# A change to a kernel

A Trainium2 kernel in raw Bass. Each change is traced through the code before it is run; then its result is given, and at the end why.

## The inputs

From the reference program:

~~~python
D_MODEL = 1024
BATCH = 1
SEQ = 256
DEPTH = 2
D_FF = 2816
EPS = 1e-6
NSA_HEADS = 8
NSA_KV_GROUPS = 2
HEAD_DIM = 64
NSA_WIDTH = NSA_HEADS * HEAD_DIM
KV_WIDTH = NSA_KV_GROUPS * HEAD_DIM
CMP_BLOCK = 32
CMP_STRIDE = 16
CMP_HIDDEN = 128
SLC_BLOCK = 64
RATIO = SLC_BLOCK // CMP_STRIDE
SLC_TOP_N = 16
WINDOW = 512
Q_BLOCK = 128
FORCE_BONUS = 1e4
CONV_WIDTH = 512
CONV_K = 3
IN_SIZES = (NSA_WIDTH, 3 * NSA_HEADS, KV_WIDTH, KV_WIDTH, KV_WIDTH, KV_WIDTH,
            KV_WIDTH, KV_WIDTH, CONV_WIDTH, CONV_WIDTH, CONV_WIDTH)
IN_COLS = sum(IN_SIZES)
IN_SPLITS = tuple(int(s) for s in np.cumsum(IN_SIZES)[:-1])
MIX_OUT = NSA_WIDTH + CONV_WIDTH
RWKV_HEAD = 64
RWKV_HEADS = D_MODEL // RWKV_HEAD
DECAY_LORA = 64
AAA_LORA = 64
GATE_LORA = 128
LNX_EPS = 64e-5
CHUNK = 64
N_MIXERS = 2
FOX_HEADS = 16
FOX_HEAD_DIM = D_MODEL // FOX_HEADS
HGRN_EXPAND = 128
HGRN_HEADS = D_MODEL // HGRN_EXPAND
HGRN_HEAD_DIM = HGRN_EXPAND
N_FOX = (DEPTH + 1) // 2
def setup_inputs(seed=0):
    out = dict(first_inputs(seed))
    for name, value in second_inputs(seed + 1).items():
        if name != "x":
            out[name + "_2"] = value
    return out
def setup_inputs(seed=0):
    import zlib
    import numpy as np
    out = dict(_drawn_inputs(seed))
    spreads = {}
    factors = {'l0_cmp_pe_k': 8.0,
     'l1_w_dec1': 8.0,
     'l1_w_dec2': 8.0,
     'l1_ffn2_post_g': 2.978,
     'hgrn_gnorm_2': 51.713,
     'l1_lnx_b': 2.917}
    for name, (base, spread) in spreads.items():
        noise = np.random.default_rng([zlib.crc32(name.encode()), seed]).standard_normal(out[name].shape)
        drawn = base * np.exp(spread * noise) if base else spread * noise
        out[name] = __import__('jax').numpy.asarray(drawn.astype(out[name].dtype))
    for name, factor in factors.items():
        out[name] = (out[name] * factor).astype(out[name].dtype)
    return out
~~~

## The kernel

This version passes the check below. Parts that the changes do not touch are left out, as marked.

~~~python
from contextlib import ExitStack
import concourse.bass as bass
from concourse import mybir
F32 = mybir.dt.float32
F32R = mybir.dt.float32r
BF16 = mybir.dt.bfloat16
U32 = mybir.dt.uint32
ALU = mybir.AluOpType
ACT = mybir.ActivationFunctionType
AX_X = mybir.AxisListType.X
P = 128
SEQ = 256
D = 1024
KT = D // P
TT = SEQ // P
D_FF = 2816
SLAB = 2048
COLS = SLAB // KT
RING = 3
AHEAD = RING - 1
STEPS = D_FF // COLS
EPS = 1e-6
LNX_EPS = 64e-5
BIG = 1e32
STOP = 10
N_CONSTS = 5
MASKS_MADE = 43
SUBLAYERS = [("ffn", 3 * STEPS, 1), ("nsa", 17, 3), ("ffn", 3 * STEPS, 1), ("ffn", 3 * STEPS, 1), ("rwkv", 16, 3),
# ... lines 29 to 40 left out
COL = {name: KT * i for i, name in enumerate(vector_names())}
N_VEC = KT * len(COL)
CONV_COL = N_VEC
PE_COL = CONV_COL + 16
GNORM_COL = PE_COL + 64
VEC_COLS = GNORM_COL + 1
SMALL, SMALL_COLS = {}, 0
# ... lines 48 to 51 left out
def build(nc, xT_dram, slabs_dram, vec_dram, small_dram, yT_dram, n_slabs):
    ctx = ExitStack()
    with ctx:
        def sb(name, shape, dt=F32):
            return ctx.enter_context(nc.sbuf_tensor(name, shape, dt))
        def sem(name):
            return ctx.enter_context(nc.semaphore(name))
        X = sb("residual", [P, KT, SEQ])
        RAW = sb("slab_raw", [P, RING, SLAB])
        HI = sb("slab_hi", [P, RING, SLAB], F32R)
        LO = sb("slab_lo", [P, RING, SLAB], F32R)
        XH = sb("operand_hi", [P, KT, SEQ], F32R)
        XL = sb("operand_lo", [P, KT, SEQ], F32R)
        MH = sb("mixed_hi", [P, KT, SEQ], F32R)
        ML = sb("mixed_lo", [P, KT, SEQ], F32R)
        SQ = sb("squares", [P, KT, SEQ])
        NS = sb("norm_scratch", [P, 5 * SEQ])
        RSTD, RSTD_POST, STD = (NS[:, SEQ * i:SEQ * (i + 1)] for i in range(3))
        EPSILON = sb("epsilons", [P, 2])
        TABLE = sb("table_preloads", [P, 40])
        VEC = sb("vectors", [P, VEC_COLS])
        SMALLW = sb("small_weights", [P, SMALL_COLS])
        MEAN = sb("mean_matrix", [P, P])
        ZERO = sb("zeros", [P, 512], BF16)
        IDENT = sb("identity", [P, P])
        LMASK = sb("level_masks", [P, 7, 2, P], BF16)
        CARRY = sb("carry", [P, SEQ])
        SCR = sb("stage_scratch", [P, 13100])
        PS = ctx.enter_context(nc.psum_tensor("psum", [P, 8, 512], F32))
        ACC = PS[:, 0:4, :].rearrange("p b (h t) -> p (b h) t", h=2)
        NORMED = SCR[:, 0:1024].rearrange("p (k t) -> p k t", k=4)
        GATE, UP = PS[:, 4, :], PS[:, 5, :]
        MS_PRE, MS_POST = PS[:, 6, 0:SEQ], PS[:, 7, 0:SEQ]
# ... lines 85 to 111 left out
        def m_off(l, side):
            return (1 << l) if side == 0 else 0
        def slab(ring, n):
            return ring[:, n % RING, :].rearrange("p (k n) -> p k n", k=KT)
        def rows(ring, n):
            return ring[:, n % RING, :].rearrange("p (k n) -> p k n", k=2)
        class Order:
            def __init__(self, engine, semaphore):
                self.engine, self.semaphore, self.n = engine, semaphore, 0
            def after(self, instruction):
                self.n += 1
                instruction.then_inc(self.semaphore, 1)
                self.engine.wait_ge(self.semaphore, self.n)
        def split_hi(act, n, i=0):
            act.wait_ge(raw_loaded[n % RING], (i + n // RING) * 16 + 16)
            if n >= RING:
                act.wait_ge(products_done, i * RING + n - RING + 1)
            act.activation(HI[:, n % RING, :], RAW[:, n % RING, :], ACT.Copy).then_inc(hi_ready, 1)
        def split_lo(dve, n, i=0):
            dve.wait_ge(hi_ready, i * RING + n + 1)
            dve.tensor_tensor(LO[:, n % RING, :], RAW[:, n % RING, :], HI[:, n % RING, :].bitcast(F32),
                              ALU.subtract).then_inc(lo_ready, 1)
        def turn_hi(act, n, i=0):
            if n + AHEAD < n_slabs:
                split_hi(act, n + AHEAD, i)
        def turn_lo(dve, n, i=0):
            if n + AHEAD < n_slabs:
                split_lo(dve, n + AHEAD, i)
        def product(pe, out, w, x, start, stop):
            pe.matmul(out, w[0], x[0], start=start, stop=False, skip_group_check=True)
            pe.matmul(out, w[0], x[1], start=False, stop=False, skip_group_check=True)
            return pe.matmul(out, w[1], x[0], start=False, stop=stop, skip_group_check=True)
        def pre_squares(act, s):
            for b in range(4):
                act.wait_ge(x_ready, KT * s + 2 * b + 2)
                act.activation(SQ[:, 2 * b:2 * b + 2, :], X[:, 2 * b:2 * b + 2, :], ACT.Square).then_inc(sq_ready, 1)
# ... lines 148 to 157 left out
        def pre_std(act, s):
            act.wait_ge(ms_ready, s + 1)
            act.activation(STD, MS_PRE, ACT.Sqrt, bias=EPSILON[:, 0:1]).then_inc(std_ready, 1)
        def pre_rstd(dve, s):
            dve.wait_ge(std_ready, s + 1)
            dve.reciprocal(RSTD, STD).then_inc(rstd_ready, 1)
        def preload(act, function):
            preloads[0] += 1
            act.activation(TABLE[:, preloads[0] - 1:preloads[0]], EPSILON[:, 0:1], function)
# ... lines 167 to 175 left out
        def post_mean(pe, s, b):
            pe.wait_ge(ysq_ready, 4 * s + b + 1)
            for k in (2 * b, 2 * b + 1):
                last = pe.matmul(MS_POST, MEAN[:], SQ[:, k, :], start=k == 0, stop=k == KT - 1)
            if b == 3:
                last.then_inc(yms_ready, 1)
        def post_std(act, s):
            act.wait_ge(yms_ready, s + 1)
            act.activation(STD, MS_POST, ACT.Sqrt, bias=EPSILON[:, 0:1]).then_inc(ystd_ready, 1)
# ... lines 185 to 200 left out
        def ffn_lo(dve, op, col, k):
            dve.wait_ge(xh_ready, KT * op + k + 1)
            dve.wait_ge(x_ready, KT * sublayer_of[op] + k + 1)
            dve.scalar_tensor_tensor(XL[:, k, :], X[:, k, :], VEC[:, col + k:col + k + 1], XH[:, k, :].bitcast(F32),
                                     ALU.mult, ALU.subtract).then_inc(xl_ready, 1)
        HH, HL = MH[:, 0:2, :], ML[:, 0:2, :]
        GS, US, SILU, HID = (SCR[:, 512 * i:512 * (i + 1)] for i in range(4))
        RSTD2 = RSTD.unsqueeze(1).to_broadcast([P, 2, SEQ])
        def two(ap):
            return ap.rearrange("p (h t) -> p h t", h=2)
# ... lines 211 to 220 left out
            def gate_turn(n, j, i=0):
                act.wait_ge(gate_taken, j + STEPS * f + 1)
                act.activation(SILU, GS, ACT.Silu).then_inc(silu_ready, 1)
            def hidden_hi(j):
                act.wait_ge(hidden_ready, j + STEPS * f + 1)
                act.activation(HH, two(HID), ACT.Copy).then_inc(hh_ready, 1)
# ... lines 227 to 229 left out
            def step(n, j, i=0):
                turn_hi(act, n, i)
                gate_turn(n, j, i)
                turn_hi(act, n + 1, i)
                turn_hi(act, n + 2, i)
                act.wait_ge(products_done, i * RING + n + 3)
                hidden_hi(j)
# ... lines 237 to 252 left out
            def gate_turn(n, j, i=0):
                dve.wait_ge(products_done, i * RING + n + 1)
                dve.wait_ge(rstd_ready, s + 1)
                dve.tensor_tensor(two(GS), two(GATE), RSTD2, ALU.mult).then_inc(gate_taken, 1)
            def up_turn(n, j, i=0):
                turn_lo(dve, n, i)
                dve.wait_ge(products_done, i * RING + n + 1)
                dve.tensor_tensor(two(US), two(UP), RSTD2, ALU.mult).then_inc(up_taken, 1)
                dve.wait_ge(up_taken, j + STEPS * f + 1)
                dve.wait_ge(silu_ready, j + STEPS * f + 1)
                dve.tensor_tensor(HID, US, SILU, ALU.mult).then_inc(hidden_ready, 1)
            def hidden_lo(j):
                dve.wait_ge(hh_ready, j + STEPS * f + 1)
                dve.tensor_tensor(HL, two(HID), HH.bitcast(F32), ALU.subtract).then_inc(hl_ready, 1)
# ... lines 267 to 269 left out
            def step(n, j, i=0):
                turn_lo(dve, n, i)
                gate_turn(n, j, i)
                up_turn(n + 1, j, i)
                turn_lo(dve, n + 2, i)
                hidden_lo(j)
# ... lines 276 to 280 left out
        def open_outputs(pe, s):
            for b in range(4):
                if b == 0 and s:
                    pe.wait_ge(x_ready, KT * (s + 1))
                pe.matmul(PS[:, b, :], ZERO[:, 0:P], ZERO[:], start=True, stop=False, skip_group_check=True)
        def keep_warm(pe, n):
            for _ in range(n):
                pe.matmul(GATE, ZERO[:, 0:P], ZERO[:], start=True, stop=True, skip_group_check=True)
# ... lines 289 to 317 left out
        def column_products(pe, n, bank, i=0, op=None, x=(XH, XL), tiles=(0, 1)):
            pe.wait_ge(lo_ready, i * RING + n + 1)
            for m in tiles:
                for k in range(KT):
                    if op is not None and m == 0:
                        pe.wait_ge(xl_ready, KT * op + k + 1)
                    w = [slab(r, n)[:, k, m * P:(m + 1) * P] for r in (HI, LO)]
                    last = product(pe, bank[:, m * SEQ:(m + 1) * SEQ], w, (x[0][:, k, :], x[1][:, k, :]), k == 0, k == KT - 1)
            if 1 in tiles:
                last.then_inc(products_done, 1)
# ... lines 328 to 344 left out
        N_H, N_G, HD, N_CMP = 8, 2, 64, 16
        UNITS = [(j, qt, hh) for j in range(4) for qt in range(TT) for hh in range(2)]
        HN = SCR[:, 0:2048].rearrange("p (k t) -> p k t", k=KT)
        QT = SCR[:, 2048:3072].rearrange("p (j t) -> p j t", j=4)
        KTB = SCR[:, 3072:4096].rearrange("p (b g t) -> p b g t", b=2, g=2)
        VB = SCR[:, 4096:4608].rearrange("p (b t c) -> p b t c", b=2, t=2)
        KV2 = SCR[:, 4608:5696].rearrange("p (v g t) -> p v g t", v=2, g=2)
        KV3H, KV3L = (m[:].rearrange("p k t -> p (k t)")[:, 0:1632].rearrange("p (v g t) -> p v g t", v=2, g=3) for m in (MH, ML))
        POSITION = VEC[:, PE_COL:PE_COL + 64].rearrange("p (v n) -> p v n", v=2)
        GELU = SCR[:, 5696:5760].rearrange("p (v n) -> p v n", v=2)
        HB = SCR[:, 5760:5764]
        KC2 = SCR[:, 5764:5796]
        VC = SCR[:, 5796:5924]
        GATES = SCR[:, 5924:5972]
        DIST = SCR[:, 5972:6516].rearrange("p (q s) -> p q s", q=2)
        SB = SCR[:, 6516:7572].rearrange("p (b s) -> p b s", b=2)
        PB = SCR[:, 7572:8628].rearrange("p (b s) -> p b s", b=2)
        MX = SCR[:, 8628:8636].rearrange("p (b s) -> p b s", b=2)
        NM = SCR[:, 8636:8644].rearrange("p (b s) -> p b s", b=2)
        SM = SCR[:, 8644:8652].rearrange("p (b s) -> p b s", b=2)
        RC = SCR[:, 8652:8660].rearrange("p (b s) -> p b s", b=2)
        PTS = SCR[:, 8660:9940].rearrange("p (b s) -> p b s", b=2)
        CC, CU, CB = (SCR[:, 9940 + 512 * i:9940 + 512 * (i + 1)] for i in range(3))
        Z = SCR[:, 11476:11992].rearrange("p (m t) -> p m t", m=2)
        YC = SCR[:, 11992:12504].rearrange("p (m t) -> p m t", m=2)
        DISTI = SCR[:, 12504:13048].bitcast(mybir.dt.int32)
        OUT = PS[:, 6, :].rearrange("p (j t) -> p j t", j=2)
        BANK = [PS[:, 4, :], PS[:, 5, :]]
# ... lines 373 to 382 left out
        def mixer_operand_act(act, mixer, op):
            for k in range(KT):
                act.wait_ge(hn_ready, KT * mixer + k + 1)
                act.activation(XH[:, k, :], HN[:, k, :], ACT.Copy).then_inc(xh_ready, 1)
# ... lines 387 to 396 left out
        def token_products(pe, n, out, cols, x=(XH, XL)):
            for t in range(TT):
                for k in range(KT):
                    w = [slab(r, n)[:, k, cols[0]:cols[1]] for r in (HI, LO)]
                    xt = [y[:, k, t * P:(t + 1) * P] for y in x]
                    last = product(pe, out[t], xt, w, k == 0, k == KT - 1)
            return last
# ... lines 404 to 411 left out
            for qt in range(TT):
                for part, (a, b, base, step) in enumerate([(0, 16, qt * P - 31, -16), (16, 272, qt * P, -1)]):
                    d = DIST[:, qt, a:b]
                    pool.affine_select(out=d, in_=d, compare_op=ALU.is_ge, fill=BIG, base=base,
                                       pattern=[[step, b - a]], channel_multiplier=1).then_inc(pool_order, 1)
            pool.wait_ge(pool_order, 10)
            for qt in range(TT):
                pool.memset(DIST[:, qt, 15:16], BIG)
            pool.memset(KV2[:, :, :, 255:272], 0.0)
            pool.memset(Z[:, :, 0:2], 0.0).then_inc(consts_made, 1)
        def nsa_act(act, order, s, n0, op, col):
            pre_squares(act, s)
            pre_std(act, s)
            mixer_operand_act(act, 0, op)
            for m in (KV3H, KV3L):
                act.activation(m[:, :, 2, 32:272], ZERO[:, 0:480].rearrange("p (v n) -> p v n", v=2), ACT.Copy)
            act.activation(KV3H[:, :, 2, 0:32], POSITION, ACT.Copy).then_inc(xh_ready, KT)
            act.wait_ge(gates_ready, 1)
            act.activation(GATES, PS[:, 7, 0:48], ACT.Sigmoid).then_inc(gates_taken, 1)
            for i in range(2):
                turn_hi(act, n0 + i)
                act.wait_ge(products_done, n0 + i + 1)
                act.activation(QT[:, 2 * i:2 * i + 2, :], two(BANK[i % 2]), ACT.Copy, scale=HD ** -0.5).then_inc(nsa_taken, 1)
            turn_hi(act, n0 + 2)
            act.wait_ge(consts_made, N_CONSTS)
            act.wait_ge(products_done, n0 + 3)
            for v in range(2):
                for g in range(N_G):
                    src = BANK[0][HD * g:HD * g + HD, v * SEQ:(v + 1) * SEQ]
                    act.activation(KV2[0:HD, v, g, 0:SEQ], src, ACT.Copy)
                    last = act.activation(KV2[HD:P, v, g, 0:SEQ - 1], src[:, 1:SEQ], ACT.Copy)
            last.then_inc(nsa_taken, 1)
            act.wait_ge(nsa_taken, 3)
            act.activation(KV3H[:, :, 0:2, :], KV2, ACT.Copy).then_inc(xh_ready, KT)
            for b in range(2):
                turn_hi(act, n0 + 3 + b)
                act.wait_ge(products_done, n0 + 4 + b)
                bank = BANK[(3 + b) % 2]
                for g in range(N_G):
                    for half in range(2):
                        act.activation(KTB[HD * half:HD * half + HD, b, g, :], bank[HD * g:HD * g + HD, 0:SEQ], ACT.Copy)
                act.activation(VB[:, b, :, :], bank[:, SEQ:2 * SEQ].rearrange("p (t c) -> p t c", t=2), ACT.Copy).then_inc(nsa_taken, 1)
            for v in range(2):
                turn_hi(act, n0 + 5 + v)
                act.wait_ge(products_done, n0 + 6 + v)
                bank = BANK[(5 + v) % 2]
                order.after(act.activation(HB[:, 2 * v:2 * v + 2], bank[:, 32:34], ACT.Copy))
                act.activation(GELU[:, v, :], bank[:, 0:32], ACT.Gelu_apprx_tanh, bias=HB[:, 2 * v:2 * v + 1]).then_inc(nsa_taken, 1)
            act.wait_ge(cmp_ready, 1)
            act.activation(KC2, PS[:, 7, 0:32], ACT.Copy)
            act.activation(VC[0:N_CMP, :], PS[0:N_CMP, 7, 64:192], ACT.Copy).then_inc(cmp_taken, 1)
            def conv_take(i):
                act.wait_ge(products_done, n0 + 8 + i)
                if i == 3:
                    act.wait_ge(conv_out, 1)
                act.activation((CC, CU, CB)[i % 3], PS[:, 7, :], ACT.Copy).then_inc(nsa_taken, 1)
            def conv_hi(c):
                act.wait_ge(conv_out, c + 1)
                act.activation(MH[:, 4 + 2 * c:6 + 2 * c, :], two(CB), ACT.Copy).then_inc(convh_ready, 1)
            def exps(u):
                j, qt, hh = UNITS[u]
                nk = P * (qt + 1)
                act.wait_ge(nm_ready, u + 1)
                if u >= 2:
                    act.wait_ge(pt_ready, u - 1)
                for i, (a, b) in enumerate([(0, 16), (16, 16 + nk), (16 + nk, 16 + 2 * nk)]):
                    last = act.activation(PB[:, u % 2, a:b], SB[:, u % 2, a:b], ACT.Exp, bias=NM[:, u % 2, i:i + 1],
                                          accum_out=SM[:, u % 2, i:i + 1])
                last.then_inc(exp_ready, 1)
            def take_pt(u):
                j, qt, hh = UNITS[u]
                nk = P * (qt + 1)
                act.wait_ge(pt_ready, u + 1)
                if u >= 2:
                    act.wait_ge(o_ready, u - 1)
                act.activation(PTS[:, u % 2, 0:nk], PS[:, 4, 0:nk], ACT.Copy)
                act.activation(PTS[0:N_CMP, u % 2, 512:640], PS[0:N_CMP, 4, 256:384], ACT.Copy).then_inc(pt_taken_a, 1)
            def out_hi(j):
                act.wait_ge(o_ready, 4 * j + 4)
                act.activation(MH[:, j, :], OUT[:, j % 2, :], ACT.Copy).then_inc(oh_ready, 1)
            for u in range(16):
                exps(u)
                if u:
                    take_pt(u - 1)
                if u % 4 == 0 and u:
                    out_hi(u // 4 - 1)
                if u in (7, 13):
                    conv_hi(u // 8)
                if u % 2 == 0 and 2 <= u <= 12:
                    conv_take(u // 2 - 1)
                if u % 2 == 0 and u <= 10:
                    turn_hi(act, n0 + 7 + u // 2)
            take_pt(15)
            out_hi(3)
            for i in range(4):
                turn_hi(act, n0 + 13 + i)
            post_squares(act, s, n0 + 17)
            post_std(act, s)
        def nsa_dve(dve, order, s, n0, op, col, post_col):
            pre_rstd(dve, s)
            mixer_norm_dve(dve, s, 0, col, op)
            for i in range(3):
                turn_lo(dve, n0 + i)
            dve.wait_ge(xh_ready, KT * (op + 2))
            dve.tensor_tensor(KV3L[:, :, 2, 0:32], POSITION, KV3H[:, :, 2, 0:32].bitcast(F32), ALU.subtract).then_inc(xl_ready, KT)
            dve.wait_ge(xh_ready, KT * (op + 3))
            dve.tensor_tensor(KV3L[:, :, 0:2, :], KV2, KV3H[:, :, 0:2, :].bitcast(F32), ALU.subtract).then_inc(xl_ready, KT)
            for i in range(3, 7):
                turn_lo(dve, n0 + i)
            def conv(c):
                dve.wait_ge(nsa_taken, 9 + 3 * c)
                if c:
                    dve.wait_ge(convh_ready, 1)
                order.after(dve.tensor_tensor(Z[:, :, 2:258], two(CC), two(CU), ALU.mult))
                for m in range(2):
                    w = [VEC[:, CONV_COL + 4 * tap + 2 * c + m:CONV_COL + 4 * tap + 2 * c + m + 1] for tap in range(4)]
                    order.after(dve.tensor_scalar(YC[:, m, :], Z[:, m, 0:256], w[0], w[3], ALU.mult, ALU.add))
                    order.after(dve.scalar_tensor_tensor(YC[:, m, :], Z[:, m, 1:257], w[1], YC[:, m, :], ALU.mult, ALU.add))
                    order.after(dve.scalar_tensor_tensor(YC[:, m, :], Z[:, m, 2:258], w[2], YC[:, m, :], ALU.mult, ALU.add))
            def conv_gate(c):
                dve.wait_ge(nsa_taken, 10 + 3 * c)
                dve.tensor_tensor(two(CB), two(CB), YC, ALU.mult).then_inc(conv_out, 1)
            def conv_lo(c):
                dve.wait_ge(convh_ready, c + 1)
                dve.tensor_tensor(ML[:, 4 + 2 * c:6 + 2 * c, :], two(CB), MH[:, 4 + 2 * c:6 + 2 * c, :].bitcast(F32),
                                  ALU.subtract).then_inc(convl_ready, 1)
            def bias(u):
                j, qt, hh = UNITS[u]
                nk = P * (qt + 1)
                slope = -2.0 ** -(2 * j + hh + 1)
                dve.wait_ge(scores_ready, u + 1)
                if u >= 2:
                    dve.wait_ge(exp_ready, u - 1)
                bank = 2 * (u % 2)
                dve.scalar_tensor_tensor(SB[:, u % 2, 0:16 + nk], DIST[:, qt, 0:16 + nk], slope, PS[:, bank, 0:16 + nk],
                                         ALU.mult, ALU.add)
                dve.scalar_tensor_tensor(SB[:, u % 2, 16 + nk:16 + 2 * nk], DIST[:, qt, 16:16 + nk], slope,
                                         PS[:, bank + 1, 0:nk], ALU.mult, ALU.add).then_inc(biased, 1)
                dve.wait_ge(biased, u + 1)
                dve.reduce_max(MX[:, u % 2, 0:1], SB[:, u % 2, 0:16], AX_X)
                order.after(dve.reduce_max(MX[:, u % 2, 1:3], SB[:, u % 2, 16:16 + 2 * nk].rearrange("p (b s) -> p b s", b=2), AX_X))
                dve.tensor_scalar(NM[:, u % 2, 0:3], MX[:, u % 2, 0:3], -1e20, -1.0, ALU.max, ALU.mult).then_inc(nm_ready, 1)
            def normalize(u):
                j, qt, hh = UNITS[u]
                nk, h = P * (qt + 1), 2 * j + hh
                dve.wait_ge(exp_ready, u + 1)
                r = RC[:, u % 2, 0:3]
                order.after(dve.tensor_scalar(r, SM[:, u % 2, 0:3], 1e-30, None, ALU.max))
                order.after(dve.reciprocal(r, r))
                order.after(dve.tensor_tensor(r, r, GATES[:, qt * 24 + 3 * h:qt * 24 + 3 * h + 3], ALU.mult))
                for i, (a, b) in enumerate([(0, 16), (16, 16 + nk), (16 + nk, 16 + 2 * nk)]):
                    last = dve.tensor_scalar(PB[:, u % 2, a:b], PB[:, u % 2, a:b], RC[:, u % 2, i:i + 1], None, ALU.mult)
                last.then_inc(prob_ready, 1)
            def take_pt(u):
                j, qt, hh = UNITS[u]
                nk = P * (qt + 1)
                dve.wait_ge(pt_ready, u + 1)
                if u >= 2:
                    dve.wait_ge(o_ready, u - 1)
                dve.tensor_copy(PTS[:, u % 2, 256:256 + nk], PS[:, 5, 0:nk]).then_inc(pt_taken_d, 1)
            def out_lo(j):
                dve.wait_ge(oh_ready, j + 1)
                dve.tensor_tensor(ML[:, j, :], OUT[:, j % 2, :], MH[:, j, :].bitcast(F32), ALU.subtract).then_inc(ol_ready, 1)
            dve.wait_ge(gates_taken, 1)
            bias(0)
            bias(1)
            for u in range(16):
                normalize(u)
                if u + 2 < 16:
                    bias(u + 2)
                if u:
                    take_pt(u - 1)
                if u % 4 == 0 and u:
                    out_lo(u // 4 - 1)
                if u in (5, 11):
                    conv(u // 8)
                if u in (7, 13):
                    conv_gate(u // 8)
                if u in (8, 14):
                    conv_lo(u // 14)
                if u % 2 == 0 and u <= 10:
                    turn_lo(dve, n0 + 7 + u // 2)
            take_pt(15)
            out_lo(3)
            for i in range(4):
                turn_lo(dve, n0 + 13 + i)
            post_add(dve, order, s, post_col)
        def nsa_pe(pe, s, n0, op):
            pre_mean(pe, s, mixer=True)
            pe.wait_ge(small_loaded, 16)
            pe.wait_ge(consts_made, N_CONSTS)
            g_cols = SMALLW[:, SMALL["g"][0]:SMALL["g"][0] + KT * 24].rearrange("p (k n) -> p k n", k=KT)
            if s:
                pe.wait_ge(x_ready, KT * (s + 1))
            for t in range(TT):
                for k in range(KT):
                    pe.wait_ge(hn_ready, k + 1)
                    last = pe.matmul(PS[:, 7, 24 * t:24 * t + 24], HN[:, k, t * P:(t + 1) * P], g_cols[:, k, :],
                                     start=k == 0, stop=k == KT - 1)
            last.then_inc(gates_ready, 1)
            opening_products(pe, n0, op)
            pe.wait_ge(nsa_taken, 1)
            column_products(pe, n0 + 2, BANK[0])
            for b in range(2):
                n, bank = n0 + 3 + b, BANK[(3 + b) % 2]
                pe.wait_ge(nsa_taken, 2 + b)
                pe.wait_ge(lo_ready, n + 1)
                for k in range(KT):
                    product(pe, bank[:, 0:SEQ], [slab(r, n)[:, k, 0:P] for r in (HI, LO)], (XH[:, k, :], XL[:, k, :]),
                            k == 0, k == KT - 1)
                last = token_products(pe, n, [bank[:, SEQ + P * t:SEQ + P * (t + 1)] for t in range(TT)], (P, 2 * P))
                last.then_inc(products_done, 1)
            pe.wait_ge(xl_ready, KT * (op + 3))
            pe.wait_ge(gates_taken, 1)
            for v, name in enumerate(("w2_k", "w2_v")):
                n, bank = n0 + 5 + v, BANK[(5 + v) % 2]
                pe.wait_ge(nsa_taken, 4 + v)
                pe.wait_ge(lo_ready, n + 1)
                w1 = [r[:, n % RING, :].rearrange("p (l n) -> p l n", l=16) for r in (HI, LO)]
                for l in range(16):
                    x = [y[:, v, :, 2 * l:2 * l + 241:16] for y in (KV3H, KV3L)]
                    last = product(pe, bank[:, 0:48].rearrange("p (g n) -> p g n", g=3), [w[:, l, :] for w in w1], x, l == 0, l == 15)
                last.then_inc(products_done, 1)
            for v, name in enumerate(("w2_k", "w2_v")):
                w2 = SMALLW[:, SMALL[name][0]:SMALL[name][0] + 64]
                pe.wait_ge(nsa_taken, 6 + v)
                for g in range(N_G):
                    if v == 0:
                        for half in range(2):
                            pe.matmul(PS[HD * half:HD * half + HD, 7, 16 * g:16 * g + 16], w2, GELU[:, 0, 16 * g:16 * g + 16],
                                      start=True, stop=True)
                    else:
                        last = pe.matmul(PS[0:N_CMP, 7, 64 + 64 * g:128 + 64 * g], GELU[:, 1, 16 * g:16 * g + 16], w2,
                                         start=True, stop=True)
            last.then_inc(cmp_ready, 1)
            pe.wait_ge(nsa_taken, 7)
            pe.wait_ge(cmp_taken, 1)
            def scores(u):
                j, qt, hh = UNITS[u]
                nk, g, a = P * (qt + 1), j // 2, HD * hh
                if u >= 2:
                    pe.wait_ge(biased, u - 1)
                bank = 2 * (u % 2)
                q = QT[a:a + HD, j, qt * P:(qt + 1) * P]
                pe.matmul(PS[:, bank, 0:16], q, KC2[a:a + HD, 16 * g:16 * g + 16], start=True, stop=True)
                pe.matmul(PS[:, bank, 16:16 + nk], q, KTB[a:a + HD, 0, g, 0:nk], start=True, stop=True)
                pe.matmul(PS[:, bank + 1, 0:nk], q, KTB[a:a + HD, 1, g, 0:nk], start=True, stop=True).then_inc(scores_ready, 1)
            def transposes(u):
                j, qt, hh = UNITS[u]
                nk = P * (qt + 1)
                pe.wait_ge(prob_ready, u + 1)
                if u:
                    pe.wait_ge(pt_taken_a, u)
                    pe.wait_ge(pt_taken_d, u)
                for b in range(qt + 1):
                    pe.transpose(PS[:, 4, b * P:(b + 1) * P], PB[:, u % 2, 16 + b * P:16 + (b + 1) * P], IDENT[:])
                    pe.transpose(PS[:, 5, b * P:(b + 1) * P], PB[:, u % 2, 16 + nk + b * P:16 + nk + (b + 1) * P], IDENT[:])
                pe.transpose(PS[0:N_CMP, 4, 256:384], PB[:, u % 2, 0:16], IDENT[:]).then_inc(pt_ready, 1)
            def values(u):
                j, qt, hh = UNITS[u]
                g = j // 2
                pe.wait_ge(pt_taken_a, u + 1)
                pe.wait_ge(pt_taken_d, u + 1)
                if u % 4 == 0 and j:
                    pe.wait_ge(ol_ready, j)
                out = OUT[HD * hh:HD * hh + HD, j % 2, qt * P:(qt + 1) * P]
                pe.matmul(out, VC[0:N_CMP, HD * g:HD * g + HD], PTS[0:N_CMP, u % 2, 512:640], start=True, stop=False)
                for b in range(2):
                    for kb in range(qt + 1):
                        last = pe.matmul(out, VB[:, b, kb, HD * g:HD * g + HD], PTS[:, u % 2, 256 * b + P * kb:256 * b + P * (kb + 1)],
                                         start=False, stop=b == 1 and kb == qt)
                last.then_inc(o_ready, 1)
            scores(0)
            scores(1)
            for u in range(16):
                if u + 2 < 16:
                    scores(u + 2)
                transposes(u)
                if u:
                    values(u - 1)
                if u < 12:
                    if u % 2 == 0 and u:
                        pe.wait_ge(nsa_taken, 7 + u // 2)
                    column_products(pe, n0 + 7 + u // 2, PS[:, 7, :], tiles=(u % 2,))
            values(15)
            pe.wait_ge(biased, 16)
            open_outputs(pe, s)
            pe.wait_ge(convl_ready, 2)
            for i in range(4):
                if i < 2:
                    pe.wait_ge(ol_ready, 2 * i + 2)
                row_products(pe, n0 + 13 + i, MH[:, 2 * i:2 * i + 2, :], ML[:, 2 * i:2 * i + 2, :], end=s if i == 3 else None)
        DECAY = 2.718281828459045 ** -0.5
        NJ, TOPS = KT, 7
        V0 = SCR[:, 0:2048].rearrange("p (c n) -> p c n", c=2)
        XX = SCR[:, 2048:4096].rearrange("p (k t) -> p k t", k=KT)
        XI = [SCR[:, 4096 + 2048 * i:6144 + 2048 * i].rearrange("p (k t) -> p k t", k=KT) for i in range(2)]
        XI.append(SQ)
        RT = SCR[:, 8192:10240].rearrange("p (k t) -> p k t", k=KT)
        KF = SCR[:, 10240:12288].rearrange("p (k t) -> p k t", k=KT)
        WM, AM, GM = SCR[0:64, 12288:12544], SCR[0:64, 12544:12800], SCR[:, 12800:13056]
        RN = SCR[:, 13056:13088]
        OMK = SCR[:, 13088:13096]
        NT4 = SCR[:, 2048:2560].rearrange("p (q n) -> p q n", q=4)
        ODD = [SCR[:, 7424 + 256 * i:7680 + 256 * i] for i in range(3)] + [SQ[:, 6, :], SQ[:, 7, :]]
        ODD.append(SMALLW[:, SMALL["g"][0]:SMALL["g"][0] + 256])
        G3 = [[x.rearrange("p (h n) -> p h n", h=2) for x in xs] for xs in
              ([SCR[:, 2560 + 256 * i:2816 + 256 * i] for i in range(6)], ODD)]
        TIS = [x.rearrange("p (q n) -> p q n", q=4) for x in (SCR[:, 4096:5120], NS[:, 0:1024])]
        NTS = SCR[:, 5120:5632].rearrange("p (c n) -> p c n", c=2)
        KR = [SCR[:, 5632 + 512 * i:6144 + 512 * i].rearrange("p (c w t) -> p c w t", c=2, w=2) for i in range(2)]
        BETA, KH, RK = (SCR[:, 6656 + 256 * i:6912 + 256 * i] for i in range(3))
        S_T, A_T, C_T, D_T, EX, KKN = (SQ[:, i, :] for i in range(6))
        EN, EP = S_T, C_T
        RFREE = SMALLW[:, SMALL["dec1"][0]:SMALL["dec1"][0] + 2048]
        TOK0, RS, U_S, Y_C, YQ, BV, FO = (RFREE[:, 256 * i:256 * (i + 1)] for i in range(7))
        TOKS = [TOK0, NS[:, 1024:1280]]
        ST = RFREE[:, 1792:1920]
        RMN, RVR, RBS, SF = (RFREE[:, 1920 + 8 * i:1928 + 8 * i] for i in range(4))
        HSEL = sb("head_columns", [P, 2])
        MASK2 = sb("strict_inclusive", [P, 2 * P], BF16)
        rk_taken, rk_x, rk_mid, rk_mid_taken = (sem("rwkv_" + x) for x in ("bank_taken", "operand", "lora_mid", "lora_mid_taken"))
        rk_ksq, rk_n2, rk_n2max, rk_n2root, rk_n2done = (sem("rwkv_kk_" + x) for x in ("squares", "sums", "bounded", "root", "norm"))
        class Steps:
            def __init__(self, name, steps):
                self.semaphore, self.steps = sem(name), steps
            def at(self, j, step):
                return len(self.steps) * j + self.steps.index(step) + 1
        levels = [(l, c) for l in range(1, TOPS) for c in range(2)]
        pe_inv = [x + "%d%d" % lc for l in range(1, TOPS) for x, lc in
                  (("nt", (l, 0)), ("nt", (l, 1)), ("tnt", (l, 0)), ("tnt", (l, 1)))]
        ew_pe, ew_act, ew_dve = (Steps("rwkv_factors_" + e, x) for e, x in (
            ("tensor", ["lora", "norm"]), ("scalar", ["sigmoid", "exp"]), ("vector", ["kk", "exponents", "factors"])))
        in_pe = Steps("rwkv_inverse_tensor", ["matrices"] + pe_inv)
        in_act = Steps("rwkv_inverse_scalar", ["identity", "tokens"] + ["nt%d%d" % lc for lc in levels])
        in_dve = Steps("rwkv_inverse_vector", ["first", "masked1", "masked0"] + ["t%d%d" % lc for lc in levels])
        po_pe = Steps("rwkv_output_tensor", ["r0", "u0", "y0", "state", "r1", "u1", "y1", "turned"])
        po_act = Steps("rwkv_output_scalar", ["r0", "u0", "r1", "u1", "std", "hi"])
        po_dve = Steps("rwkv_output_vector", ["state", "variance", "normed", "output", "lo"])
        def rwkv_pool(pool):
            pool.memset(MASK2[:], 1.0).then_inc(pool_order, 1)
            pool.wait_ge(pool_order, 12)
            for w in range(2):
                v = MASK2[:, P * w:P * (w + 1)]
                pool.affine_select(out=v, in_=v, compare_op=ALU.is_ge, fill=0.0, base=w - 1, pattern=[[1, P]],
                                   channel_multiplier=-1).then_inc(consts_made, 1)
        def rwkv_act(act, order, s, n0, op, col):
            pre_squares(act, s)
            pre_std(act, s)
            def operand(i, hi):
                for k in range(KT):
                    act.wait_ge(rk_x, KT * i + k + 1)
                    act.activation(hi[:, k, :], XI[(0, 1, None, None, 2)[i]][:, k, :], ACT.Copy).then_inc(xh_ready, 1)
            def take(i):
                turn_hi(act, n0 + i)
                act.wait_ge(products_done, n0 + i + 1)
                bank = two(BANK[i % 2])
                if i < 8:
                    last = act.activation((RT, KF)[i // 4][:, 2 * (i % 4):2 * (i % 4) + 2, :], bank, ACT.Copy)
                else:
                    last = act.activation(V0[:, :, 256 * (i - 8):256 * (i - 7)], bank, ACT.Copy)
                last.then_inc(rk_taken, 1)
            operand(0, XH)
            operand(1, MH)
            for i in range(4):
# ... lines 777 to 853 left out
            def mix(i, mu, out, tiles=range(KT)):
                for k in tiles:
                    c = COL["mu%d" % mu] + k
                    dve.scalar_tensor_tensor(out[:, k, :], XX[:, k, :], VEC[:, c:c + 1], HN[:, k, :], ALU.mult,
                                             ALU.add).then_inc(rk_x, 1)
            def lo(i, x, hi, out, tiles=range(KT)):
                for k in tiles:
                    dve.wait_ge(xh_ready, KT * (op + i) + k + 1)
                    dve.tensor_tensor(out[:, k, :], x[:, k, :], hi[:, k, :].bitcast(F32), ALU.subtract).then_inc(xl_ready, 1)
# ... lines 863 to 965 left out
                def masked(c, w):
                    out = NT4[:, 2 * c:2 * c + 2, :] if w == 0 else G3[j % 2][2 * (w - 1) + c]
                    mask = MASK2[:, P * (w % 2):P * (w % 2) + P]
                    return dve.tensor_tensor(out, PS[:, 2 * c:2 * c + 2, P * w:P * (w + 1)], mask[:, None, :].to_broadcast([P, 2, P]), ALU.mult)
# ... lines 970 to 1012 left out
            def small(name, m):
                return SMALLW[:, SMALL[name][0]:SMALL[name][0] + KT * m].rearrange("p (k n) -> p k n", k=KT)
            def lora(i, name, m, x, bank):
                w = small(name, m)
                for k in range(KT):
                    pe.wait_ge(rk_x, KT * i + k + 1)
                    last = pe.matmul(PS[0:m, bank, 0:SEQ], w[:, k, :], x[:, k, :], start=k == 0, stop=k == KT - 1)
                last.then_inc(rk_mid, 1)
# ... lines 1021 to 1136 left out
                        pe.matmul(out, rb[:, hh, :], U_S[:, a], start=not c, stop=False, skip_group_check=True)
                        last = pe.matmul(out, rk[:, hh, :], v, start=False, stop=True, skip_group_check=True)
                    last.then_inc(po_pe.semaphore, 1)
                    if c == 0:
                        for hh, a, v in heads:
                            pe.matmul(PS[a, 3, SEQ:SEQ + HD], tok[:, a], U_S[:, a], start=True, stop=False)
                            last = pe.matmul(PS[a, 3, SEQ:SEQ + HD], tok[:, P + HD * hh:P + HD * hh + HD], v, start=False, stop=True)
                        last.then_inc(po_pe.semaphore, 1)
            def turned(j):
                pe.wait_ge(po_dve.semaphore, po_dve.at(j, "normed"))
                for c in range(2):
                    pe.transpose(PS[:, 2, P * c:P * (c + 1)], Y_C[:, P * c:P * (c + 1)], IDENT[:])
                    pe.transpose(PS[:, 2, SEQ + P * c:SEQ + P * (c + 1)], BV[:, P * c:P * (c + 1)], IDENT[:])
                g2 = SMALLW[:, SMALL["g2"][0]:SMALL["g2"][0] + D][:, P * j:P * (j + 1)]
                pe.matmul(PS[:, 3, 0:SEQ], g2, GM, start=True, stop=True).then_inc(po_pe.semaphore, 1)
            factors(0)
            for j in range(NJ):
                inverse(j)
            for c in range(2):
                for step in "ruy":
                    output(NJ - 1, c, step)
            turned(NJ - 1)
            pe.wait_ge(po_dve.semaphore, po_dve.at(NJ - 1, "output"))
            open_outputs(pe, s)
            for i in range(4):
                pe.wait_ge(po_dve.semaphore, po_dve.at(2 * i + 1, "lo"))
                row_products(pe, n0 + 12 + i, MH[:, 2 * i:2 * i + 2, :], ML[:, 2 * i:2 * i + 2, :], end=s if i == 3 else None)
        F_UNITS = [(j, qt, hh) for j in range(8) for qt in range(TT) for hh in range(2)]
        FQ = SCR[:, 2048:4096].rearrange("p (j t) -> p j t", j=8)
        FK = SCR[:, 4096:6144].rearrange("p (j t) -> p j t", j=8)
        FV = SCR[:, 6144:8192].rearrange("p (t c) -> p t c", t=2)
        FS = SCR[:, 8192:8704].rearrange("p (b s) -> p b s", b=2)
        FP = SCR[:, 8704:9216].rearrange("p (b s) -> p b s", b=2)
        FPT = SCR[:, 9216:9728].rearrange("p (b s) -> p b s", b=2)
        FST = SCR[:, 9728:9736].rearrange("p (b s) -> p b s", b=2)
        F_Z, F_L, F_ONES, F_NEGC = (SCR[0:16, 9736 + SEQ * i:9736 + SEQ * (i + 1)] for i in range(4))
        CAUSAL = sb("causal_mask", [P, 2 * P], BF16)
        fox_taken = sem("fox_bank_taken")
        forget_ready, forget_abs, forget_ln, forget_done = (sem("fox_forget_" + x) for x in ("ready", "abs", "ln", "done"))
        fs_ready, fs_taken, fm_ready, fe_ready, fp_ready = (sem("fox_" + x) for x in ("scores", "scores_taken", "max", "exp", "probs"))
        fpt_ready, fpt_taken, fo_ready, foh_ready, fol_ready = (sem("fox_" + x) for x in ("pt", "pt_taken", "out", "out_hi", "out_lo"))
        def fox_pool(pool):
            pool.memset(CAUSAL[:], 0.0).then_inc(pool_order, 1)
            pool.wait_ge(pool_order, 11)
            pool.affine_select(out=CAUSAL[:, P:2 * P], in_=CAUSAL[:, P:2 * P], compare_op=ALU.is_ge, fill=-1e30, base=0,
                               pattern=[[-1, P]], channel_multiplier=1).then_inc(consts_made, 1)
        def fox_act(act, order, s, n0, op, col):
            pre_squares(act, s)
            pre_std(act, s)
            mixer_operand_act(act, 2, op)
            act.wait_ge(forget_abs, 1)
            order.after(act.activation(F_L, F_L, ACT.Exp, scale=-1.0))
            act.activation(F_L, F_L, ACT.Ln, bias=F_ONES[:, 0:1]).then_inc(forget_ln, 1)
            for i in range(12):
                turn_hi(act, n0 + i)
                act.wait_ge(products_done, n0 + i + 1)
                bank = two(BANK[i % 2])
                if i < 4:
                    last = act.activation(FQ[:, 2 * i:2 * i + 2, :], bank, ACT.Copy, scale=HD ** -0.5)
                elif i < 8:
                    last = act.activation(FK[:, 2 * i - 8:2 * i - 6, :], bank, ACT.Copy)
                else:
                    last = act.activation(FV[:, :, 256 * (i - 8):256 * (i - 7)], bank, ACT.Copy)
                last.then_inc(fox_taken, 1)
            def exps(u):
                nk = P * (F_UNITS[u][1] + 1)
                act.wait_ge(fm_ready, u + 1)
                if u >= 2:
                    act.wait_ge(fpt_ready, u - 1)
                act.activation(FP[:, u % 2, 0:nk], FS[:, u % 2, 0:nk], ACT.Exp, bias=FST[:, u % 2, 1:2],
                               accum_out=FST[:, u % 2, 2:3]).then_inc(fe_ready, 1)
            def take_pt(u):
                nk = P * (F_UNITS[u][1] + 1)
                act.wait_ge(fpt_ready, u + 1)
                if u >= 2:
                    act.wait_ge(fo_ready, u - 1)
                act.activation(FPT[:, u % 2, 0:nk], PS[:, 2 + u % 2, 0:nk], ACT.Copy).then_inc(fpt_taken, 1)
            def out_hi(j):
                act.wait_ge(fo_ready, 4 * j + 4)
                act.activation(MH[:, j, :], PS[:, 6 + j % 2, 0:SEQ], ACT.Copy).then_inc(foh_ready, 1)
            for u in range(32):
                exps(u)
                if u:
                    take_pt(u - 1)
                if u % 4 == 1 and u > 4:
                    out_hi(u // 4 - 1)
            take_pt(31)
            out_hi(7)
            for i in range(4):
                turn_hi(act, n0 + 12 + i)
            post_squares(act, s, n0 + 16)
            post_std(act, s)
        def fox_dve(dve, order, s, n0, op, col, post_col):
            pre_rstd(dve, s)
            mixer_norm_dve(dve, s, 2, col, op)
            order.after(dve.memset(F_ONES, 1.0))
            dve.wait_ge(forget_ready, 1)
            order.after(dve.tensor_scalar(F_Z, PS[0:16, 7, 0:SEQ], SMALLW[0:16, SMALL["b_f"][0]:SMALL["b_f"][0] + 1], None, ALU.add))
            dve.scalar_tensor_tensor(F_L, F_Z, -1.0, F_Z, ALU.mult, ALU.max).then_inc(forget_abs, 1)
            dve.wait_ge(forget_ln, 1)
            order.after(dve.scalar_tensor_tensor(F_Z, F_Z, 0.0, F_L, ALU.min, ALU.subtract))
            order.after(dve.tensor_tensor_scan(F_NEGC, F_ONES, F_Z, 0.0, ALU.mult, ALU.add))
            dve.tensor_scalar(F_NEGC, F_NEGC, -1.0, None, ALU.mult).then_inc(forget_done, 1)
            for i in range(12):
                turn_lo(dve, n0 + i)
            def mask(u):
                nk = P * (F_UNITS[u][1] + 1)
                dve.wait_ge(fs_ready, u + 1)
                if u >= 2:
                    dve.wait_ge(fe_ready, u - 1)
                dve.tensor_tensor_reduce(out=FS[:, u % 2, 0:nk], in0=PS[:, u % 2, 0:nk], in1=CAUSAL[:, 2 * P - nk:2 * P],
                                         scale=1.0, scalar=-3e38, op0=ALU.add, op1=ALU.max,
                                         accum_out=FST[:, u % 2, 0:1]).then_inc(fs_taken, 1)
                dve.wait_ge(fs_taken, u + 1)
                dve.tensor_scalar(FST[:, u % 2, 1:2], FST[:, u % 2, 0:1], -1.0, None, ALU.mult).then_inc(fm_ready, 1)
            def normalize(u):
                nk = P * (F_UNITS[u][1] + 1)
                dve.wait_ge(fe_ready, u + 1)
                order.after(dve.reciprocal(FST[:, u % 2, 3:4], FST[:, u % 2, 2:3]))
                dve.tensor_scalar(FP[:, u % 2, 0:nk], FP[:, u % 2, 0:nk], FST[:, u % 2, 3:4], None, ALU.mult).then_inc(fp_ready, 1)
            def out_lo(j):
                dve.wait_ge(foh_ready, j + 1)
                dve.tensor_tensor(ML[:, j, :], PS[:, 6 + j % 2, 0:SEQ], MH[:, j, :].bitcast(F32), ALU.subtract).then_inc(fol_ready, 1)
            mask(0)
            mask(1)
            for u in range(32):
                normalize(u)
                if u + 2 < 32:
                    mask(u + 2)
                if u % 4 == 1 and u > 4:
                    out_lo(u // 4 - 1)
            out_lo(7)
            for i in range(4):
                turn_lo(dve, n0 + 12 + i)
            post_add(dve, order, s, post_col)
        def fox_pe(pe, s, n0, op):
            pre_mean(pe, s, mixer=True)
            f_cols = SMALLW[:, SMALL["f"][0]:SMALL["f"][0] + KT * 16].rearrange("p (k n) -> p k n", k=KT)
            for k in range(KT):
                pe.wait_ge(hn_ready, KT * 2 + k + 1)
                last = pe.matmul(PS[0:16, 7, 0:SEQ], f_cols[:, k, :], HN[:, k, :], start=k == 0, stop=k == KT - 1)
            last.then_inc(forget_ready, 1)
            opening_products(pe, n0, op)
            for i in range(2, 12):
                if i >= 2:
                    pe.wait_ge(fox_taken, i - 1)
                if i < 8:
                    column_products(pe, n0 + i, BANK[i % 2])
                else:
                    pe.wait_ge(lo_ready, n0 + i + 1)
                    out = [BANK[i % 2][:, SEQ * t:SEQ * (t + 1)] for t in range(TT)]
                    token_products(pe, n0 + i, out, (0, COLS)).then_inc(products_done, 1)
            pe.wait_ge(fox_taken, 12)
            pe.wait_ge(forget_done, 1)
            pe.wait_ge(x_ready, KT * (s + 1))
            def scores(u):
                j, qt, hh = F_UNITS[u]
                nk, a, h = P * (qt + 1), HD * hh, 2 * j + hh
                if u >= 2:
                    pe.wait_ge(fs_taken, u - 1)
                out = PS[:, u % 2, 0:nk]
                pe.matmul(out, FQ[a:a + HD, j, qt * P:(qt + 1) * P], FK[a:a + HD, j, 0:nk], start=True, stop=False)
                pe.matmul(out, IDENT[0:16, h:h + 1].to_broadcast([16, P]), F_NEGC[:, 0:nk], start=False, stop=True).then_inc(fs_ready, 1)
            def transposes(u):
                qt = F_UNITS[u][1]
                pe.wait_ge(fp_ready, u + 1)
                if u >= 2:
                    pe.wait_ge(fpt_taken, u - 1)
                for b in range(qt + 1):
                    last = pe.transpose(PS[:, 2 + u % 2, b * P:(b + 1) * P], FP[:, u % 2, b * P:(b + 1) * P], IDENT[:])
                last.then_inc(fpt_ready, 1)
            def values(u):
                j, qt, hh = F_UNITS[u]
                h = 2 * j + hh
                pe.wait_ge(fpt_taken, u + 1)
                if u % 4 == 0 and j >= 2:
                    pe.wait_ge(fol_ready, j - 1)
                out = PS[HD * hh:HD * hh + HD, 6 + j % 2, qt * P:(qt + 1) * P]
                for b in range(qt + 1):
                    last = pe.matmul(out, FV[:, b, HD * h:HD * h + HD], FPT[:, u % 2, P * b:P * (b + 1)], start=b == 0, stop=b == qt)
                last.then_inc(fo_ready, 1)
            scores(0)
            scores(1)
            for u in range(32):
# ... lines 1321 to 1323 left out
                if u:
                    values(u - 1)
            values(31)
            pe.wait_ge(fs_taken, 32)
            pe.wait_ge(fpt_taken, 32)
# ... lines 1329 to 1332 left out
        LEVELS = [0] + [1 << i for i in range(8)]
        GH = D // P
        WB = [SCR[:, 2048 * i:2048 * (i + 1)] for i in range(2)]
        GQ, GK, GB, GV = (SCR[:, 4096 + 2048 * i:6144 + 2048 * i] for i in range(4))
        FREE = SMALL["dec1"][0]
        GA = SMALLW[:, FREE:FREE + 2048]
        GX = SMALLW[:, FREE + 2048:FREE + 3072]
        GR = SMALLW[:, FREE + 4224:FREE + 4240]
        LB = SMALLW[:, FREE + 4240:FREE + 4304].rearrange("p (a k) -> p a k", a=8)
        G_SILU = SQ[:].rearrange("p k t -> p (k t)")
# ... lines 1343 to 1440 left out
            def factors(l):
                m = LEVELS[l]
                dve.wait_ge(wx_ready, l)
                w, q, k = (x.rearrange("p (b h x) -> p b h x", h=2, x=m) for x in (WB[l % 2], GQ, GK))
                dve.tensor_tensor(w[:, :, 1, :], w[:, :, 1, :], q[:, :, 1, :], ALU.mult)
                dve.tensor_tensor(w[:, :, 0, :], w[:, :, 0, :], k[:, :, 0, :], ALU.mult).then_inc(w_ready, 1)
# ... lines 1447 to 1660 left out
def kernel(**inputs):
# ... lines 1662 to 1666 left out
    def columns(w):
        for c in range(0, w.shape[1], COLS):
            slabs.append(w[:, c:c + COLS].reshape(KT, P, COLS).transpose(1, 0, 2).reshape(P, SLAB))
    def row_blocks(w):
        for r in range(0, w.shape[0], 2 * P):
            slabs.append(w[r:r + 2 * P].reshape(2, P, D).transpose(1, 0, 2).reshape(P, SLAB))
    def ffn(gate, up, down):
        for j in range(STEPS + 1):
            if j < STEPS:
                columns(gate[:, COLS * j:COLS * (j + 1)])
                columns(up[:, COLS * j:COLS * (j + 1)])
            if j:
                row_blocks(down[COLS * (j - 1):COLS * j])
    def named_ffn(name):
        ffn(a[name + "_w_gate"], a[name + "_w_up"], a[name + "_w_down"])
# ... lines 1682 to 1712 left out
    def vector(name):
        if name.startswith("gain"):
            return a["norm_gains_2"][int(name[4]), int(name[5])]
        if name.startswith("mu"):
            return a["l1_mu"][int(name[2])]
        if name.startswith("lb"):
            return a["hgrn_lb_table_2"][int(name[2])]
        return a[name]
# ... lines 1721 to 1728 left out
    def put(name, w):
        c, n = SMALL[name]
        small[:w.shape[0], c:c + n] = w
    def tiled(w):
        return w.reshape(KT, P, -1).transpose(1, 0, 2).reshape(P, -1)
# ... lines 1734 to 1746 left out
    args = [nc.dram_tensor("in_" + name, v.shape, F32, kind="ExternalInput").ap() for name, v in arrays.items()]
    args.append(nc.dram_tensor("out_yT", (D, SEQ), F32, kind="ExternalOutput").ap())
# ... lines 1749 to 1752 left out
~~~

## The check

Each version is built for the chip and then run in the instruction-level simulator with its race detector on. The run must end, and the outputs must be finite and agree with the reference within bounds. A version can fail by a data race, a semaphore race, a deadlock, NaN or inf, wrong values, a read of memory that it has not written, or a refusal by the build. The simulator fills memory that was never written with NaN and refuses most reads of bytes that still belong to an earlier tile.

## Change 1, to the kernel above

~~~diff
--- before.py
+++ after.py
@@ -489,10 +489,12 @@
             def out_hi(j):
                 act.wait_ge(o_ready, 4 * j + 4)
                 act.activation(MH[:, j, :], OUT[:, j % 2, :], ACT.Copy).then_inc(oh_ready, 1)
+            exps(0)
             for u in range(16):
-                exps(u)
                 if u:
                     take_pt(u - 1)
+                if u + 1 < 16:
+                    exps(u + 1)
                 if u % 4 == 0 and u:
                     out_hi(u // 4 - 1)
                 if u in (7, 13):
@@ -576,11 +578,11 @@
             bias(0)
             bias(1)
             for u in range(16):
+                if u:
+                    take_pt(u - 1)
                 normalize(u)
                 if u + 2 < 16:
                     bias(u + 2)
-                if u:
-                    take_pt(u - 1)
                 if u % 4 == 0 and u:
                     out_lo(u // 4 - 1)
                 if u in (5, 11):
@@ -687,12 +689,12 @@
                 if u + 2 < 16:
                     scores(u + 2)
                 transposes(u)
-                if u:
-                    values(u - 1)
                 if u < 12:
                     if u % 2 == 0 and u:
                         pe.wait_ge(nsa_taken, 7 + u // 2)
                     column_products(pe, n0 + 7 + u // 2, PS[:, 7, :], tiles=(u % 2,))
+                if u:
+                    values(u - 1)
             values(15)
             pe.wait_ge(biased, 16)
             open_outputs(pe, s)
@@ -1214,10 +1216,12 @@
             def out_hi(j):
                 act.wait_ge(fo_ready, 4 * j + 4)
                 act.activation(MH[:, j, :], PS[:, 6 + j % 2, 0:SEQ], ACT.Copy).then_inc(foh_ready, 1)
+            exps(0)
             for u in range(32):
-                exps(u)
                 if u:
                     take_pt(u - 1)
+                if u + 1 < 32:
+                    exps(u + 1)
                 if u % 4 == 1 and u > 4:
                     out_hi(u // 4 - 1)
             take_pt(31)
~~~

### Trace

1. Hunks in order.
   - nsa_act: `exps(0)` is hoisted. Each trip u then runs `take_pt(u - 1)`, `exps(u + 1)`, `out_hi`, `conv_hi`, `conv_take`, `turn_hi`. Touches PB, SB, NM, SM, PTS, PSUM bank 4, exp_ready, pt_taken_a.
   - nsa_dve: `take_pt(u - 1)` moves ahead of `normalize(u)` and `bias(u + 2)`. Touches PTS columns 256 on, PSUM bank 5, pt_taken_d.
   - nsa_pe: `values(u - 1)` moves behind `pe.wait_ge(nsa_taken, 7 + u // 2)` and `column_products`. Touches bank 6, bank 7, o_ready, products_done.
   - fox_act: the same hoist for fox. Touches FP, FS, FST, FPT, fe_ready, fpt_taken.

2. nsa_act: does `exps(u + 1)` overwrite PB or SM while still in use? For u = 1, `exps(2)` writes PB slot 0 after `act.wait_ge(pt_ready, u - 1)` with its argument 2, so pt_ready >= 1. That increment rides on the last transpose of unit 0, which reads slot 0. Transposes(0) followed prob_ready 1, which is after normalize(0) read SM slot 0. The slots are safe. NM slot 0 is written by bias(2), which waits exp_ready 1, so exps(0) has already read it.

3. nsa_dve: can `take_pt(0)` at u = 1 wait on something DVE itself has yet to do? It needs pt_ready 1, hence prob_ready 1 from normalize(0) in trip 0. PE's scores(3) comes ahead of transposes(1), not of transposes(0), and scores(2) needs only biased 1. For u = 3, take_pt(2) needs pt_ready 3 (prob_ready 3 from trip 2) and o_ready 1. No wait there points at later DVE work.

4. Counting nsa_taken, all increments printed in nsa_act: the QT pair gives 2, KV2 gives 3, the two b trips give 5, the two GELU trips give 7. conv_take(0) in trip u = 2 gives 8, and conv_take(1) in trip u = 4 gives 9.

5. PE first trips.
   - u = 0: scores(2), transposes(0), column_products(n0+7, tile 0), with no nsa_taken wait.
   - u = 1: scores(3), transposes(1), tile 1 and products_done n0+8, then values(0), o_ready 1.
   - u = 2: transposes(2), wait nsa_taken 8. ACT trip 2 is take_pt(1), exps(3), conv_take(0). take_pt(1) needs pt_ready 2. exps(3) needs nm_ready 4, given by bias(3) in DVE trip 1. There is no `out_hi`, because `u % 4 == 0` fails. conv_take(0) needs products_done n0+8, already given. So 8 arrives, and values(1) follows, o_ready 2.
   - u = 3: transposes(3), n0+8 tile 1 and products_done n0+9, values(2), o_ready 3.

6. Trip u = 4: can nsa_taken 9 arrive? PE runs scores(6) and transposes(4), then stops at `pe.wait_ge(nsa_taken, 7 + u // 2)`, i.e. 9. values(3), the fourth o_ready increment, is now placed after this wait. ACT trip 4 runs take_pt(3) (pt_ready 4, o_ready 2, both met) and exps(5) (nm_ready 6 from DVE trip 3, pt_ready 4). Then comes `out_hi(u // 4 - 1)`, that is out_hi(0), whose line is `act.wait_ge(o_ready, 4 * j + 4)`, so o_ready >= 4. conv_take(1), which alone makes nsa_taken 9, is below it on the same ACT stream.

7. Could another source supply either value? o_ready is incremented once per `values` call, and only values(0) to values(2) precede the PE wait, so it stands at 3. nsa_taken stands at 8, and the rest of nsa_act's conv_takes are later still. The Trainium skill's architecture page says each engine has its own instruction stream and synchronizes only by semaphores, so nothing carries either engine past its wait. PE waits for ACT's 9 and ACT waits for PE's 4: a cycle independent of timing. In the old order values(3) came ahead of the PE wait, which broke it.

8. Remaining place, fox_act: exps(u+1) needs fm_ready u+2 from mask(u+1), issued by DVE trip u-1, and fpt_ready u. FP slot reuse is covered by that fpt_ready. Lines of the fox_pe loop are left out, so its order is not judged further; nsa precedes it in any case if SUBLAYERS order holds.

9. Weighing: the moved NSA accesses in steps 2 and 3 are ordered. The cycle in step 6 is certain on every schedule and is met in the fifth NSA trip. The forecast is a stop with PE waiting for nsa_taken 9 and ACT for o_ready 4.

Verdict before the run: it deadlocks (chance of passing: 2 in 100).

### Result

The version deadlocked.

~~~text
DeadlockException: Deadlock detected!
simulate(): machine quiescent with 9 timeline(s) still parked — deadlock:
  Core 0: ACT waits for PE, PE waits for ACT.
  The program has branches, so an instruction said to be still to come may never run.
  Core 0: ACT is stuck at I-451 (Activation, kernel.py:491): nsa_out_ready (Sem147) is 3 and must be >= 4. PE I-6104 (Matmult, kernel.py:683) would add 1, but comes 30 instructions after I-6073, where PE is stuck; 12 more instructions would add to it.
  Core 0: PE is stuck at I-6073 (EventSemaphore, just before kernel.py:141): nsa_bank_taken (Sem132) is 8 and must be >= 9. ACT I-453 (Activation, kernel.py:467) would add 1, but comes 1 instruction after I-451, where ACT is stuck; 4 more instructions would add to it.
  Core 0: PL is stuck at I-13280 (EventSemaphore, just after kernel.py:758): barrier_Pool_Activation_PE_DVE_SP_gather (Sem96) is 0 and must be >= 4. SP I-13277 (Drain, just after kernel.py:1580) would add 1, but comes 9 instructions after I-13285, where SP is stuck; 3 more instructions would add to it.
  Core 0: DVE is stuck at I-2502 (TensorTensor, kernel.py:576): nsa_out_hi_ready (Sem148) is 0 and must be >= 1. ACT I-451 (Activation, kernel.py:491) would add 1, but ACT is stuck at it; 3 more instructions would add to it.
  Co
~~~

## Trying a fix

Step 6 found this fault: ACT's I-451 is out_hi(0), with nsa_out_ready at 3 of 4, and PE's I-6073 is the wait with nsa_bank_taken at 8 of 9. ACT must call conv_take before out_hi; that also cures trip 8 and keeps the change's PE order.

~~~diff
--- before.py
+++ after.py
@@ -496,10 +496,10 @@
                 if u + 1 < 16:
                     exps(u + 1)
-                if u % 4 == 0 and u:
-                    out_hi(u // 4 - 1)
                 if u in (7, 13):
                     conv_hi(u // 8)
                 if u % 2 == 0 and 2 <= u <= 12:
                     conv_take(u // 2 - 1)
+                if u % 4 == 0 and u:
+                    out_hi(u // 4 - 1)
                 if u % 2 == 0 and u <= 10:
                     turn_hi(act, n0 + 7 + u // 2)
~~~

In trip 4 conv_take(1) needs only products_done n0+9, given by PE trip 3, so nsa_taken reaches 9, values(3) runs and out_hi(0) gets its 4. In trip 8 conv_take(3) also needs conv_out 1, given by DVE trip 7 from nsa_taken 10. DVE's out_lo and PE's values still wait for out_hi's results. No count changes. The left-out lines of the fox loop carry the remaining risk, which looks small. Chance of passing: 91 in 100.

The patched version passed the check.

The pass confirms that the patched NSA and fox orders end with correct outputs in the simulator; the patched version was not run on a chip. The patch cures the cycle in trips 4 and 8 and keeps every hunk of the change. It gives up `out_hi` ahead of `conv_take`: `out_hi` now stands behind the `products_done` wait of `conv_take`. In trip 8 `out_hi(1)` also stands behind `act.wait_ge(conv_out, 1)`, but `conv_hi(0)` in ACT's trip 7 has already waited for that count. Moving `values` back ahead of PE's wait would also break this cycle (not run), but undoes that hunk.

## Why change 1 failed

The deciding rule comes from the code and from the Trainium skill's architecture page: each engine has its own instruction stream, and the engines synchronize only by semaphores, so two engines whose waits each need an increment behind the other's wait never go on. Before the change `out_hi` also stood ahead of `conv_take`; PE's `values(u - 1)` preceding its own wait protected these lines. A chip would hang too (not run); the skill's hang page names an unsatisfiable set of waits as a cause.

The trace in hindsight. The forecast of the trace was right. Steps 6 and 7 decided it and hold: the first sets PE's wait against the wait of `out_hi(0)`, the second shows that no other source supplies either count. Step 8 rested in part on left-out fox_pe lines and said so. The patched version leaves the hoisted `exps`, the moved DVE `take_pt` and the fox hoist in place and passed, which agrees with steps 2, 3 and 8 for the simulator; no run tested one of these hunks alone.

To carry over. When a change moves a producer behind a wait on one engine, find the instruction that meets that wait and check, trip by trip, that nothing ahead of it on its own engine waits for the moved producer, directly or through another engine.
